# A change to a kernel

A Trainium2 kernel in raw Bass. Each change is traced through the code before it is run; then its result is given, and at the end why.

## The inputs

From the reference program:

~~~python
D_MODEL = 1024
BATCH = 1
SEQ = 512
DEPTH = 2
HEAD_DIM = 64
ROPE_DIMS = HEAD_DIM // 4
ROPE_THETA = 500000.0
Q_BLOCK = 128
CONV_W = 3
CONV_WIDTH = 512
DIFF_HEADS = 4
DIFF_V_DIM = 2 * HEAD_DIM
NSA_HEADS = 8
NSA_GROUPS = 2
NSA_HPG = NSA_HEADS // NSA_GROUPS
CMP_BLOCK = 32
CMP_STRIDE = 16
SEL_BLOCK = 64
SEL_TOPK = 16
N_LOCAL_SEL = 2
WINDOW = 512
PHI_HIDDEN = 128
BRANCH_WIDTH = 512
N_BRANCHES = 3
D_FF = 2816
ALPHA = (2 * DEPTH) ** 0.25
BETA = (8 * DEPTH) ** -0.25
LN_EPS = 1e-5
NEG = -1e30
BIG = 1e30
COL_SIZES = (CONV_WIDTH, CONV_WIDTH, CONV_WIDTH,
             DIFF_HEADS * 2 * HEAD_DIM, DIFF_HEADS * 2 * HEAD_DIM, DIFF_HEADS * DIFF_V_DIM,
             NSA_HEADS * HEAD_DIM, 6 * NSA_GROUPS * HEAD_DIM, N_BRANCHES * NSA_HEADS,
             N_BRANCHES * D_MODEL)
D_IN = sum(COL_SIZES)
SPLIT_POINTS = tuple(int(c) for c in np.cumsum(COL_SIZES)[:-1])
N_MIXERS = 2
N_A_LAYERS = (DEPTH + 1) // 2
N_B_LAYERS = DEPTH // 2
RMS_EPS = 1e-6
def setup_inputs(seed=0):
    out = dict(first_inputs(seed))
    for name, value in second_inputs(seed + 1).items():
        if name != "x":
            out[name + "_2"] = value
    return out
def setup_inputs(seed=0):
    import zlib
    import numpy as np
    out = dict(_drawn_inputs(seed))
    spreads = {}
    factors = {'diff_lambda': 2.957,
     'diff_subln': 6.569,
     'ffn_conv_b': 3.234,
     'a_gate_b_2': 8.0,
     'b_w1_2': 8.0,
     'b_w2_2': 8.0,
     'b_a0_2': 3.055,
     'b_a1_2': 3.023,
     'b_a2_2': 3.154,
     'b_gn_b_2': 8.0,
     'nsa_cmp_pos': 4.416,
     'a_conv_b_2': 3.256,
     'a_b_out_2': 3.48}
    for name, (base, spread) in spreads.items():
        noise = np.random.default_rng([zlib.crc32(name.encode()), seed]).standard_normal(out[name].shape)
        drawn = base * np.exp(spread * noise) if base else spread * noise
        out[name] = __import__('jax').numpy.asarray(drawn.astype(out[name].dtype))
    for name, factor in factors.items():
        out[name] = (out[name] * factor).astype(out[name].dtype)
    return out
~~~

## The kernel

This version passes the check below. Parts that the changes do not touch are left out, as marked.

~~~python
import concourse.bass as bass
from concourse import mybir
from concourse.alu_op_type import AluOpType as ALU
from contextlib import ExitStack
import math
import numpy as np
F32 = mybir.dt.float32
F32R = mybir.dt.float32r
ACT = mybir.ActivationFunctionType
AXX = mybir.AxisListType.X
P = 128
S = 512
# ... lines 13 to 16 left out
HD = 64
DH = 4
NH = 8
NG = 2
HPG = NH // NG
CMP_BLOCK, CMP_STRIDE = 32, 16
NCMP = (S - CMP_BLOCK) // CMP_STRIDE + 1
DFF = 2816
FT = DFF // P
# ... lines 26 to 29 left out
RING = 4
CHUNK = 8 * P
C_Z, C_DV, C_VSG, C_PHI, C_MERGE, C_WO, C_UP, C_DOWN = 28, 4, 4, 4, 36, 8, 2 * FT, 24
# ... lines 33 to 35 left out
B_PHI = B_DV0 + 1
B_DV = B_PHI + C_PHI
# ... lines 38 to 41 left out
CPL = B_DOWN + C_DOWN
# ... lines 43 to 60 left out
for _name, _n in (("ident", P), ("lane", P), ("maskneg", P), ("mean", P), ("cmask", ST * NCMP),
# ... lines 62 to 102 left out
SPL = CPL - C_PHI
def n_split(c):
    if c < CPL:
        return c if c <= B_PHI else c - C_PHI
# ... lines 107 to 142 left out
        return copy_at(l, u, i - 2)
    if u > 0:
        return copy_at(l, u - 1, HEADS_OF[u - 1] - 2 + i)
    return copy_at(l - 1, NU - 1, 2 + i) if l > 0 else None
def readers_before(l, u):
    return l * NU + (max(u - 1, 0) if UNITS[u][0] == "diff" else u)
NGATE = 3 * KT
Y_N = 12 + KT
assert NU == NGATE
B_BR = B_MERGE + NGATE
def build(nc, a, out, stop=None):
    ctx = ExitStack()
    with ctx:
        def sb(name, shape, dt=F32):
            return ctx.enter_context(nc.sbuf_tensor(name, shape, dt))
        def sem(name):
            return ctx.enter_context(nc.semaphore(name))
        ps = ctx.enter_context(nc.psum_tensor("ps", [P, 8, 512], F32))
        def both(name, shape):
            base = -(-nc.sbuf_base // 32) * 32
            whole = sb(name, shape)
            return whole, nc.alloc_sbuf_tensor_at(name + "_r", shape, F32R, offset=base)
        ARENA = 73
        arena_base = -(-nc.sbuf_base // 32) * 32
        sb("arena", [P, ARENA, S])
        def over(name, first, n, dt=F32):
            return nc.alloc_sbuf_tensor_at(name, [P, n, S], dt, offset=arena_base + first * S * 4)[:]
        ring, RL = both("ring", [P, RING, CHUNK])
        RHF, RH = both("rounded", [P, RING, CHUNK])
        X, XL = over("X", 0, KT), over("X_lo", 0, KT, F32R)
        AH = over("source_hi", 8, KT, F32R)
        XH, XHF = AH, AH.bitcast(F32)
        Z = over("Z", 16, 28)
        PROB, PT = Z[:, 0:8, :], Z[:, 8:12, :]
        Y, YL = over("Y", 44, 12), over("Y_lo", 44, 12, F32R)
        SCR = Y[:, 4:12, :]
        PAIR = [over(f"PAIR{b}", 56 + 4 * b, RING) for b in range(2)]
        YB = over("YB", 56, ST).rearrange("p t (h d) -> p t h d", h=DH)
        YC = over("YC", 60, HPG)
        DV = over("DV", 64, ST)
        def tiles(*parts):
            return [t[:, i, :] for t in parts for i in range(t.shape[1])]
# ... lines 185 to 191 stand in the diff
        G0 = tiles(over("G0_a", 68, 5), over("G0_b", 53, 3))
        GATES = G0 + tiles(over("G1_a", 64, 4), over("G1_b", 32, 4), over("G2_a", 48, 4), over("G2_b", 40, 2), over("G2_c", 52, 1)) + [RS[:]]
        M, ML = G0, tiles(over("M_lo_a", 68, 5, F32R), over("M_lo_b", 53, 3, F32R))
        MR = tiles(over("M_hi", 56, KT, F32R))
        T1 = over("T1", 60, KT)
        FH, FL, FHR = over("F", 16, FT), over("F_lo", 16, FT, F32R), over("F_hi", 16 + FT, FT, F32R)
        FHRF = FHR.bitcast(F32)
        T = over("T", 8, KT)
        N, NL = over("N", 56, KT), over("N_lo", 56, KT, F32R)
        ZL2 = over("Z_lo", 16, 28, F32R)
        HW, HL = over("H", 16, HALF), over("H_lo", 16, HALF, F32R)
        HR = over("H_hi", 16 + HALF, HALF, F32R)
        HRF = HR.bitcast(F32)
        PART = over("PART", 48, KT)
        MEMT, CST2T, RELU = over("MEM", 64, 4), over("CST2", 68, 4), over("RELU", 68, 4)
        MEM_HI, MEM_LO = over("MEM_hi", 40, 4, F32R), over("MEM_lo", 52, 4, F32R)
        VSG = sb("VSG", [P, ST, VSG_N])
        const_base = -(-nc.sbuf_base // 32) * 32
        MASK = sb("MASK", [P, 4 * P], mybir.dt.bfloat16)
        SOLVE_TMP = nc.alloc_sbuf_tensor_at("SOLVE_TMP", [P, 2 * P], F32, offset=const_base)
        GSIG = sb("GSIG", [P, ST, 3, NH])
        CST = sb("CST", [P, NCST])
        PAR = sb("PAR", [P, NPAR])
        H = sb("PHI", [P, 2, NG, NCMP])
        KCC = sb("KCC", [P, 32])
        VCC = sb("VCC", [32, NG, HD])
        CS = sb("CS", [P, ST, NH, NCMP])
        CM = sb("CM", [P, 4, ST * NH])
        AM = sb("AM", [P, 2, 4, 4])
        LAM = sb("LAM", [P, 2 * HD + 8])
        MS = sb("MS", [P, 2, ST * DH])
        LE = sb("LE", [P, 2, 2, 2, P + 2])
        def cst(name):
            c, n = CCOL[name]
            return CST[:, c:c + n]
        def par(name, i=0, n=None):
            c, m = PCOL[name]
            return PAR[:, c + i:c + (m if n is None else i + n)]
        landed = [sem(f"landed{j}") for j in range(RING)]
        used = sem("used")
        x_in = [sem(f"x_in{h}") for h in range(4)]
        cst_in = sem("cst_in")
# ... lines 234 to 241 left out
        cmp_step = sem("cmp_step")
# ... lines 243 to 262 left out
        FRONT, BACK = slice(0, CHUNK // 2), slice(CHUNK // 2, CHUNK)
# ... lines 264 to 424 left out
        def _(sp):
# ... lines 426 to 431 left out
            sp.dma_start(CST[:], a["cst"]).then_inc(cst_in, 16)
# ... lines 433 to 467 left out
        def _(pe):
            mm = nc.tensor.matmul
            def arrived(quad, j):
                pe.wait_ge(landed[j], quad * 16 + 16)
# ... lines 472 to 475 left out
            def warm(bank, n, t=CST):
                for _ in range(n):
                    mm(ps[:, bank, :], cst("mean"), t[:, 0:S], start=True, stop=True)
            def tile(t, k):
                return t[k] if isinstance(t, list) else t[:, k, :]
            def w(j, k):
                return ring[:, j, k * P:k * P + P]
# ... lines 483 to 561 left out
            def shift(l, i):
                pe.wait_ge((x1pre, x2pre)[i], l * RING + RING + 1)
                mm(ps[:, 4, :], cst("mean"), X[:, 0, :], start=True, stop=True).then_inc(ln["sums"], 1)
            def by_block(bank, src, start, stop):
                for b in range(ST):
                    ins = mm(ps[b * 32:b * 32 + 32, bank, 0:P], cst("mean")[:, 0:32], src[:, b * P:b * P + P], start=start, stop=stop)
                return ins
            def from_block(bank, src=RS):
                for b in range(ST):
                    row = cst("ident")[:, b * 32:b * 32 + 1].to_broadcast([P, P])
                    ins = mm(ps[:, bank, b * P:b * P + P], row, src[:, 0:P], start=True, stop=True)
                return ins
            def from_turned(bank):
                by = ps[:, bank, :].rearrange("p (b c s) -> p b c s", b=ST, s=32)
                for c in range(P // 32):
                    ins = mm(by[:, :, c, :], RS[:, c:c + 1].to_broadcast([P, P]), cst("ident"), start=True, stop=True)
# ... lines 578 to 617 left out
            def turn(l, u, i):
# ... lines 619 to 625 left out
                for kb in range(qi + 1):
                    ins = nc.tensor.transpose(ps[:, 4 + i % 2, kb * P:kb * P + P],
                                              PROB[:, (u % 2) * 4 + m, kb * P:kb * P + P], cst("ident"))
                ins.then_inc(at_tr, 1)
            def values(l, u):
# ... lines 631 to 634 left out
                    pe.wait_ge(cs_out, l * ST + u - U_CS + 1)
                else:
                    pe.wait_ge(at_out, l * NU + u)
                if kind == "diff":
                    for i in range(2):
                        copied(copy_at(l, u, i))
                        h, t = 2 * which + i, HEADS_BEFORE[u] + i
                        for kb in range(qi + 1):
                            ins = mm(ps[:, 6, i * P:i * P + P], PT[:, t % 4, kb * P:kb * P + P], DV[:, kb, h * P:h * P + P],
                                     start=(kb == 0), stop=(kb == qi))
                else:
                    copied(copy_at(l, u, 2))
                    copied(copy_at(l, u, 3))
                    for kb in range(qi + 1):
                        for g in range(NG):
                            c = kind * P + g * HD
                            ins = mm(ps[g * HD:g * HD + HD, 6, 0:2 * P], VSG[:, kb, c:c + HD], PT[:, 2 * g:2 * g + 2, kb * P:kb * P + P],
                                     start=(kb == 0), stop=(kb == qi))
                ins.then_inc(at_av, 1)
            for l in range(DEPTH):
                Q = l * (CPL // RING)
                W0 = l * SPL
                if l == 0:
                    pe.wait_ge(const_r, 1)
                    for _ in range(4):
                        mm(ps[:, 7, :], RS[:, 0:P], RS[:], start=True, stop=True)
                rounded, at = (src_hi, 0) if l == 0 else (ln["hi"], KT)
                high_first(W0, 0, XH, XL, rounded, at, x_ready, l * 16, 2, (zc, l * C_Z), 1 if l == 0 else RING - 1)
                with pe.Fori(1, Z_DQ // RING) as i:
                    for j in range(RING):
                        pe.wait_ge(zc, l * C_Z + i * RING + (j + 1))
                        product(W0 + i * RING + j, j, j, XH, XL)
                pe.wait_ge(cst_in, 16)
                pe.wait_ge(const_r, 2)
                for q in range(Z_DQ // RING, C_Z // RING):
                    for j in range(RING):
                        pe.wait_ge(zc, l * C_Z + q * RING + (j + 1))
                        product(W0 + q * RING + j, j, j, XH, XL)
                for j in range(RING):
                    tokens(W0 + (B_VSG + j), j, j, VSG_N, 4)
                pe.wait_ge(zc, l * C_Z + C_Z + 4)
                tokens(W0 + n_split(B_DV0), 0, 0, DH * P)
# ... lines 677 to 695 stand in the diff
                for g in range(NG):
                    mm(ps[:, 4, g * 32:g * 32 + NCMP], par("phi_w2k"), H[:, 0, g, :], start=True, stop=True)
                    ins = mm(ps[0:NCMP, 5, g * HD:g * HD + HD], H[:, 1, g, :], par("phi_w2v"), start=True, stop=True)
                ins.then_inc(cmp_step, 1)
                tokens(W0 + n_split(B_DV + 2), 3, 3, DH * P)
                pe.wait_ge(cmp_step, l * 6 + 6)
                for qi in range(ST):
                    for g in range(NG):
                        for r in range(HPG):
                            c = qi * P + r * 32
                            ins = mm(ps[:, 6 + g, c:c + NCMP], Z[g * HD:g * HD + HD, Z_NQ + r, qi * P:qi * P + P],
                                     KCC[g * HD:g * HD + HD, 0:NCMP], start=True, stop=True)
                    if qi == 2:
                        pe.wait_ge(tokc, l * 9 + 9)
                        scores(l, 0)
                ins.then_inc(cs_step, 1)
                def turn_cs(u, qi):
                    pe.wait_ge(cs_step, l * CS_STEPS + 5)
                    for i in range(2):
                        copied(copy_before(l, u, i))
                    for h in range(NH):
                        ins = nc.tensor.transpose(ps[0:NCMP, 4 + h // 4, (h % 4) * P:(h % 4) * P + P], CS[:, qi, h, :], cst("ident"))
                    ins.then_inc(cs_tr, 1)
                def values_cs(u, qi):
                    pe.wait_ge(cs_pt, l * ST + qi + 1)
                    pe.wait_ge(at_out, l * NU + u)
                    for g in range(NG):
                        ins = mm(ps[g * HD:g * HD + HD, 6, :], VCC[0:NCMP, g, :], SCR[0:NCMP, qi % 2 * 2 + g, :], start=True, stop=True)
                    ins.then_inc(cs_av, 1)
                for u in range(NU):
                    if u + 1 < NU:
                        scores(l, u + 1)
                    if U_CS <= u < U_SEL:
                        turn_cs(u, u - U_CS)
                    if u == 0:
                        pe.wait_ge(cs_step, l * CS_STEPS + 2)
                    else:
                        pe.wait_ge(sg, l * NGATE + u)
                    if UNITS[u][0] == "diff":
                        between = {KT - 2: lambda: (turn(l, u, 0), turn(l, u, 1))}
                    else:
                        between = {KT - 3: lambda: (turn(l, u, 0), turn(l, u, 1)), KT - 2: lambda: (turn(l, u, 2), turn(l, u, 3))}
# ... lines 738 to 741 left out
                def turn_diff():
# ... lines 743 to 745 left out
                    for c in range(4):
                        for t in range(ST):
                            ins = nc.tensor.transpose(ps[:, 4 + c, t * P:t * P + P], YB[:, t, c, :], cst("ident"))
# ... lines 749 to 813 left out
            def end_sums(h):
# ... lines 815 to 817 left out
                for b in blocks:
                    mm(ps[b * 32:b * 32 + 32, 5, 0:P], cst("mean")[:, 0:32], QS[:, b * P:b * P + P], start=True, stop=False)
                pe.wait_ge(rms_sq, 12 * KT + KT - 1 + h + 1)
                for b in blocks:
                    ins = mm(ps[b * 32:b * 32 + 32, 5, 0:P], cst("mean")[:, 0:32], SQ2[(KT - 1) % 2][:, b * P:b * P + P], start=False, stop=True)
                ins.then_inc(rms_var, 1)
            def end_spread(h):
# ... lines 825 to 827 left out
                for c in range(P // 32):
                    ins = mm(by[:, :, c, :], RS[rows, c:c + 1].to_broadcast([HD, P]), cst("ident")[rows, rows], start=True, stop=True)
                ins.then_inc(rms_fac, 1)
            def mem_squares():
                pe.wait_ge(scaled, 4 + KT)
                pe.wait_ge(mem_y, 1)
                mm(ps[:, 5, 0:S2], cst("mean"), MSUM, start=True, stop=True)
                for t in range(2):
                    ins = mm(ps[:, 5, S2 + t:S2 + t + 1], MSUM[:, t * P:t * P + P], cst("mean")[:, 0:1], start=True, stop=True)
                ins.then_inc(rms_var, 1)
            def mem_keys(first, c, bank, halfway=None):
                arrived((first + c) // RING, c % RING)
# ... lines 840 to 844 left out
            def gemm(first, tiles, hi, lo, free, base, src, bank=0, event=None, before=None, skewed=False, second=None, third=None, lanes=RING - 1, late=None, lag=1):
# ... lines 846 to 854 left out
                if event is not None:
                    other = (bank + RING) % 8
                    for j in range(RING):
                        if j == 1:
                            pe.wait_ge(in_add, IN_AT[event] + 1)
                            mm(ps[:, other + 3, :], cst("mean"), SQX[:, 0, :], start=True, stop=True).then_inc(rms_var, 1)
# ... lines 861 to 876 left out
            def tail(l):
# ... lines 878 to 881 left out
                def values(c):
                    half, j = c // RING, c % RING
                    pe.wait_ge(w_lo, n_split(B + c + half * C_MQ) + 1)
                    for t in range(2):
                        for e in range(2):
                            k, r = 2 * j + e, slice(e * 512, e * 512 + 512)
                            ins = three(ps[:, 6 - 2 * half + t, :], MNH[:, k, t * P:t * P + P], MNL[:, k, t * P:t * P + P],
# ... lines 889 to 908 left out
                def turned2(qi):
                    pe.wait_ge(m_p, l * ST + qi + 1)
                    for kb in range(2):
                        if 1 <= qi < ST - 1:
                            pe.wait_ge(m_pt, l * 2 * ST + 2 * (qi - 1) + kb + 1)
                        for h in range(MH):
                            ins = nc.tensor.transpose(ps[:, MEM_TURNED[qi] + kb, h * P:h * P + P],
                                                      MP[:, qi % 2, h, kb * P:kb * P + P], cst("ident"))
# ... lines 917 to 984 left out
            for c in range(C_LRU_GATE):
                half = c // 2
                pe.wait_ge(lru_dve, LRU_CONV + 4 * half + 4)
                arrived((B_LRU + C_LRU_IN + c) // RING, c)
# ... lines 989 to 994 left out
                for b in range(4):
                    k0 = half * 4 + (b // 2) * 2
# ... lines 997 to 1022 left out
            def key_tile(n, first=0, end=KT):
                c = key_chunk(n)
                if first == 0:
                    arrived(c // RING, c % RING)
# ... lines 1027 to 1036 left out
            def head_cast(bank, n):
                for b in range(ST):
                    for e in range(2):
                        own = b * 32 + 2 * n + e
                        ins = mm(ps[e * HD:e * HD + HD, bank, b * P:b * P + P], cst("ident")[:, own:own + 1].to_broadcast([P, HD]), ROWS[n // RING],
                                 start=True, stop=True)
                return ins
            def key_step(k, n):
                pe.wait_ge(mix, k + 1)
                if k == 0:
                    pe.wait_ge(rkv, n + 1)
                    arrived(B_RWKV // RING, n)
# ... lines 1049 to 1064 left out
            arrived(QL, 0)
# ... lines 1066 to 1071 left out
            arrived(QL, 1)
# ... lines 1073 to 1089 left out
            def value_tile(n, first=0, end=KT):
                c = B_V + n
                if first == 0:
# ... lines 1093 to 1095 left out
                    arrived(c // RING, c % RING)
# ... lines 1097 to 1102 left out
            arrived(QL, 2)
# ... lines 1104 to 1190 left out
            def heads(first=0, end=QU // 2):
                for i in range(first, end):
                    for e, half in ((0, 0), (1, 1), (1, 0), (0, 1)):
                        own, far = [slice(x * HD, x * HD + HD) for x in (half, 1 - half)]
                        yield i, e, 1 - half, slice(e * HD, e * HD + HD), own, far
            def turn_tokens(u):
                B, n0, t, c = unit(u)
                for i in range(QU // 2):
                    x = slice(i * P, i * P + P)
                    for src, dst in zip(TURNING, (TOK_BK[:, 0, x], TOK_BK[:, 1, x], TOK_V[:, x])):
                        ins = nc.tensor.transpose(dst, src[:, u % 2, i, c, :], cst("ident"))
# ... lines 1202 to 1277 left out
            def turn_output(u):
                pe.wait_ge(rw["yn"], u + 1)
                TURNED = turned_at(u)[0]
                for i in range(QU // 2):
                    ins = nc.tensor.transpose(TURNED[:, i::QU // 2, :], YTOK[u % 2][:, 2 * i:2 * i + 2, :].rearrange("p e x -> p (e x)"), cst("ident"))
# ... lines 1283 to 1332 left out
        def _(act):
# ... lines 1334 to 1350 left out
            def squared(l, i, n):
                at = l * 2 + i
                if n == KT - 3:
                    av(JUNK[:], cst("eps"), ACT.Sqrt)
# ... lines 1355 to 1358 left out
            def layer_norm(l, i, bias, following):
# ... lines 1360 to 1364 left out
                av(RS[:, 0:P // 32], every_block(QSUM[:, P:2 * P]), ACT.Sqrt, bias=cst("eps")).then_inc(s["act"], 1)
# ... lines 1366 to 1397 left out
            for l in range(DEPTH):
                C, Q = l * CPL, l * (CPL // RING)
                act.wait_ge(x_ready, l * 16 + 16)
                act.dma_start(PAR[:], a["par"][l]).then_inc(par_in, 16)
                for j in range(RING):
                    act.wait_ge(used, C + j + 1)
                    if j:
                        ahead(Q, j)
                    av(Z[:, j, :], ps[:, j, :], ACT.Copy).then_inc(zc, 1)
                def pairs(g):
                    first, r0, parts = ROPE_GROUPS[g]
                    act.wait_ge(zc, l * C_Z + 4 + Z_DQ + (g + 1) * RING)
                    if g < 2:
                        act.wait_ge(lam_step, l * 2 + 1)
                    else:
                        act.wait_ge(rope, l * NR + 4 * (g - 1))
                    for h in (0, HD):
                        for a in (0, ROPE_HALF):
                            src, dst = h + a, h + ROPE_HALF - a
                            act.dma_start(PAIR[g % 2][dst:dst + ROPE_HALF, :, :], Z[src:src + ROPE_HALF, first:first + RING, :]).then_inc(rot[g % 2], 16)
                def exchange():
                    act.wait_ge(rope, l * NR + R_KC + 1)
                    for r in range(2):
                        act.dma_start(SWAP[(1 - r) * HD:(1 - r) * HD + HD, :, :], Z[r * HD:r * HD + HD, Z_KC:Z_VC + 1, :]).then_inc(kv_swap, 16)
                with act.Fori(1, Z_DQ // RING) as i:
                    for j in range(RING):
                        act.wait_ge(used, C + i * RING + (j + 1))
                        ahead(Q + i, j)
                        av(Z[:, bass.ds(i * RING + j, 1), :], ps[:, j:j + 1, :], ACT.Copy).then_inc(zc, 1)
                for g in range(len(ROPE_GROUPS)):
                    q, first = Z_DQ // RING + g, ROPE_GROUPS[g][0]
                    for j in range(RING):
                        act.wait_ge(used, C + q * RING + (j + 1))
                        ahead(Q + q, j)
                        av(Z[:, first + j, :], ps[:, j, :], ACT.Copy).then_inc(zc, 1)
                        if first == Z_NQ and j == 1:
                            exchange()
                    pairs(g)
                def passed(c):
                    act.wait_ge(used, C + c + 1)
                    if not B_PHI <= c + 3 < B_DV:
                        round_chunk(Q + (c + 3) // RING, (c + 3) % RING)
                for c in range(B_VSG, B_DV0):
                    passed(c)
                for t in range(ST):
                    av(VSG[:, t, :], ps[:, 4 + t, 0:VSG_N], ACT.Copy).then_inc(tokc, 1)
                act.wait_ge(tokc, l * 9 + 4)
                av(GSIG[:].rearrange("p t b h -> p t (b h)"), VSG[:, :, 2 * P:VSG_N], ACT.Sigmoid).then_inc(tokc, 1)
# ... lines 1446 to 1452 stand in the diff
                    av(DV[:, t, :], ps[:, t, :], ACT.Copy).then_inc(tokc, 1)
                act.wait_ge(lam_step, l * 2 + 1)
                av(LAM[:, 2 * HD + 2:2 * HD + 4], LAM[:, 2 * HD:2 * HD + 2], ACT.Exp).then_inc(lam_step, 1)
                def turned(u, i):
                    W, t = (UNITS[u][1] + 1) * P, HEADS_BEFORE[u] + i
                    act.wait_ge(at_tr, l * NHEADS + t + 1)
                    if readers_before(l, u) > 0:
                        act.wait_ge(at_av, readers_before(l, u))
                    av(PT[:, t % 4, 0:W], ps[:, 4 + i % 2, 0:W], ACT.Copy).then_inc(at_pta, 1)
                def exps(u, m):
                    W = (UNITS[u][1] + 1) * P
                    if m % 2 == 0:
                        act.wait_ge(at_max, 2 * (l * NU + u) + m // 2 + 1)
                    if m == 0 and u >= 2:
                        act.wait_ge(at_av, l * NU + u - 1)
                    ins = av(PROB[:, (u % 2) * 4 + m, 0:W], ps[:, m, 0:W], ACT.Exp, bias=AM[:, u % 2, 1, m:m + 1],
                             scale=SCALE, accum_out=AM[:, u % 2, 2, m:m + 1])
                    if m % 2:
                        ins.then_inc(at_exp, 1)
                def gate(g):
                    act.wait_ge(used, C + B_MERGE + g + 1)
                    av(GATES[g], ps[:, 7, :], ACT.Tanh, scale=0.5).then_inc(sg, 1)
                    ahead(Q + (B_MERGE + g) // RING, g % RING)
                for m in range(4):
                    exps(0, m)
                for u in range(NU):
                    if U_CS <= u < U_SEL:
                        qi = u - U_CS
                        act.wait_ge(cs_tr, l * ST + qi + 1)
                        if qi >= 2:
                            act.wait_ge(cs_av, l * ST + qi - 1)
                        av(SCR[0:NCMP, 2 * (qi % 2):2 * (qi % 2) + 2, :], ps[0:NCMP, 4:6, :], ACT.Copy).then_inc(cs_pt, 1)
                    more, nsa = u + 1 < NU, UNITS[u][0] != "diff"
                    if more:
                        exps(u + 1, 0)
                        exps(u + 1, 1)
                    turned(u, 0)
                    if not nsa:
                        turned(u, 1)
                    if more:
                        exps(u + 1, 2)
                    if nsa:
# ... lines 1495 to 1501 left out
                    if U_SEL <= u < U_SEL + ST:
# ... lines 1503 to 1505 left out
                        av(SCR[:, t, :], YB[:, t].rearrange("p h d -> p (h d)"), ACT.Square).then_inc(yb_step, 1)
# ... lines 1507 to 1509 left out
                    if u == U_SEL + 8:
                        act.wait_ge(yb_step, l * 7 + 5)
                        av(MS[:, 1, :], MS[:, 0, :], ACT.Sqrt, bias=cst("eps"), scale=1.0 / P).then_inc(yb_step, 1)
# ... lines 1513 to 1523 left out
                for c in range(12):
                    act.wait_ge(used, C + B_BR + c + 1)
                    ahead(Q + (B_BR + c) // RING, c % RING)
# ... lines 1527 to 1530 left out
                last_slot(Q + B_WO // RING)
                merged_high(6, 7)
                for c in range(C_WO):
                    act.wait_ge(used, C + B_WO + c + 1)
                    if 0 < c < C_WO - 1:
                        ahead(Q + (B_WO + c) // RING, c % RING)
                    if c >= RING:
                        squared(l, 0, c)
                    if c == C_WO - 2:
                        ahead(Q + (B_WO + c + 1) // RING, (c + 1) % RING)
# ... lines 1541 to 1543 left out
                layer_norm(l, 0, "ln1_b", Q + B_UP // RING)
                def up(i, first):
                    for e in range(2):
                        act.wait_ge(up_h, l * FT + i * 2 + (e + 1))
                        for v in range(2):
                            j = 2 * e + v
                            act.wait_ge(used, C + B_UP + i * RING + (j + 1))
                            if j or not first:
                                ahead(Q + B_UP // RING + i, j)
# ... lines 1553 to 1556 left out
                        av(T1[:, 4 + e, :], T1[:, 2 * e, :], ACT.Gelu).then_inc(up_g, 1)
# ... lines 1558 to 1560 left out
                for c in range(C_DOWN):
                    act.wait_ge(used, C + (B_DOWN + c + 1))
                    if c < C_DOWN - 1:
                        ahead(Q + (B_DOWN + c) // RING, c % RING)
                    if c % 3 == 2 and c // 3 >= RING:
                        squared(l, 1, c // 3)
                    if c == C_DOWN - 2:
                        ahead(Q + (B_DOWN + c + 1) // RING, (c + 1) % RING)
# ... lines 1569 to 1571 left out
                layer_norm(l, 1, "ln2_b", Q + CPL // RING)
# ... lines 1573 to 1626 left out
            def tail(l):
# ... lines 1628 to 1631 left out
                def values_copied(half):
                    for t in range(2):
                        av(MV[:, t, half * 512:half * 512 + 512], ps[:, 6 - 2 * half + t, :], ACT.Copy,
# ... lines 1635 to 1780 left out
            for half in range(2):
                tiles = range(4 * half, 4 * half + 4)
                lru_gates(2 * half)
                act.wait_ge(lru_gate, 8 * half + 4)
# ... lines 1785 to 1787 left out
                lru_gates(2 * half + 1)
                if half:
# ... lines 1790 to 1793 left out
                if half:
                    lru_out_high(2, 3)
                for n in tiles:
                    act.wait_ge(lru_dve, KT + 8 * half + n % 4 + 1)
# ... lines 1798 to 1849 left out
            def rows_root(half):
                act.wait_ge(kk["sum"], 3 * half + 1)
                av(ROWS[half], ps[:, ROWS_BANK[half], 0:P], ACT.Sqrt).then_inc(kk["root"], 1)
# ... lines 1853 to 2023 left out
        def _(dve):
# ... lines 2025 to 2161 left out
            v.tensor_copy(MASK[:, 0:P], cst("ident"))
            v.tensor_copy(MASK[:, P:2 * P], cst("maskneg")).then_inc(const_r, 1)
            for l in range(DEPTH):
                C = l * CPL
# ... lines 2166 to 2169 left out
                tt(LAM[:, 0:2 * HD].rearrange("p (a d) -> p a d", a=2), lam4[:, :, 0, :], lam4[:, :, 1, :], ALU.mult)
                dve.drain()
                v.tensor_reduce(LAM[:, 2 * HD:2 * HD + 2], LAM[:, 0:2 * HD].rearrange("p (a d) -> p a d", a=2), AXX, ALU.add).then_inc(lam_step, 1)
                ts(LAM[:, 2 * HD + 6:2 * HD + 7], par("subln"), par("lam_keep"), None, ALU.mult)
                dve.wait_ge(zc, l * C_Z + 4 + Z_DQ)
                for c in range(4):
                    tt(SCR[:, 4 + c, :], Z[:, Z_AC + c, :], Z[:, Z_AV + c, :], ALU.mult)
                dve.drain()
                for c in range(4):
                    ts(Y[:, c, :], SCR[:, 4 + c, :], par("conv_a", 8 + c, 1), None, ALU.mult)
                for k in (1, 0):
                    dve.drain()
                    for c in range(4):
                        y = Y[:, c, 2 - k:S]
                        stt(y, SCR[:, 4 + c, 0:S - 2 + k], par("conv_a", 4 * k + c, 1), y, ALU.mult, ALU.add)
                dve.drain()
                for c in range(4):
                    tt(Y[:, c, :], Y[:, c, :], Z[:, Z_AB + c, :], ALU.mult)
                dve.drain()
                def turn(g):
                    first, r0, parts = ROPE_GROUPS[g]
                    dve.wait_ge(rot[g % 2], (l * 2 + g // 2 + 1) * 64)
                    for a, b in parts:
                        pair, z = PAIR[g % 2][:, a:b, :], Z[:, first + a:first + b, :]
                        table = lambda name: cst(name).unsqueeze(1).to_broadcast([P, b - a, S])
                        tt(pair, pair, table("sin"), ALU.mult)
                        tt(z, z, table("cos"), ALU.mult)
                        dve.drain()
                        tt(z, z, pair, ALU.add).then_inc(rope, b - a)
                for g in range(3):
                    turn(g)
                dve.wait_ge(kv_swap, l * 32 + 32)
                for kv in range(2):
                    for half in range(2):
                        p0 = PCOL["pos"][0] + kv * CMP_BLOCK + half * CMP_STRIDE
                        for g in range(NG):
                            for odd in range(2):
                                r = slice(odd * HD, odd * HD + HD)
                                src = Z[r, Z_KC + kv, :] if g == odd else SWAP[r, kv, :]
                                src = src.rearrange("p (n e two) -> p n e two", e=8, two=2)[:, half:half + NCMP, :, odd]
                                pos = PAR[r, p0 + odd:p0 + CMP_STRIDE:2].unsqueeze(1).to_broadcast([HD, NCMP, 8])
                                ins = tt(BLK[r, kv, half, :, g * NCMP:g * NCMP + NCMP].rearrange("p e n -> p n e"), src, pos, ALU.add)
                ins.then_inc(cmpin, 1)
                turn(3)
                dve.wait_ge(cmp_step, l * 6 + 3)
                v.tensor_copy(H[:], ps[:, 6, 0:2 * NB].rearrange("p (a g n) -> p a g n", a=2, g=NG)).then_inc(cmp_step, 1)
                dve.wait_ge(cmp_step, l * 6 + 5)
                for g in range(NG):
                    o = g * HD
                    v.tensor_copy(KCC[o:o + HD, 0:NCMP], ps[o:o + HD, 4, g * 32:g * 32 + NCMP])
                v.tensor_copy(VCC[0:NCMP, :, :], ps[0:NCMP, 5, 0:NG * HD].rearrange("p (g d) -> p g d", g=NG)).then_inc(cmp_step, 1)
                dve.wait_ge(lam_step, l * 2 + 2)
                tt(LAM[:, 2 * HD + 4:2 * HD + 5], LAM[:, 2 * HD + 3:2 * HD + 4], LAM[:, 2 * HD + 2:2 * HD + 3], ALU.subtract)
                dve.drain()
                tt(LAM[:, 2 * HD + 5:2 * HD + 6], LAM[:, 2 * HD + 4:2 * HD + 5], par("lam_init"), ALU.subtract)
                maxima(l, 0)
                dve.wait_ge(cs_step, l * CS_STEPS + 1)
                cm = cst("cmask").rearrange("p (t n) -> p t n", t=ST)
                cv = cst("cvalid").rearrange("p (t n) -> p t n", t=ST)
                for qi in range(ST):
                    for g in range(NG):
                        ins = tt(CS[:, qi, g * HPG:g * HPG + HPG, :],
                                 ps[:, 6 + g, qi * P:qi * P + P].rearrange("p (h n) -> p h n", h=HPG)[:, :, 0:NCMP],
                                 cm[:, qi].unsqueeze(1).to_broadcast([P, HPG, NCMP]), ALU.add)
                ins.then_inc(cs_step, 1)
                csf = CS[:].rearrange("p t h n -> p (t h) n")
                def compressed_maxima():
                    v.tensor_reduce(CM[:, 0, :], csf, AXX, ALU.max)
                    dve.drain()
                    tt(csf, csf, CM[:, 0, :].unsqueeze(2).to_broadcast([P, ST * NH, NCMP]), ALU.subtract).then_inc(cs_step, 1)
                def compressed_sums():
                    dve.wait_ge(cs_step, l * CS_STEPS + 4)
                    v.tensor_reduce(CM[:, 1, :], csf, AXX, ALU.add)
                    dve.drain()
                    v.reciprocal(CM[:, 2, :], CM[:, 1, :])
                    dve.drain()
                    dve.wait_ge(tokc, l * 9 + 5)
                    c2, c3 = [CM[:, i, :].rearrange("p (t h) -> p t h", t=ST) for i in (2, 3)]
                    tt(c3, c2, GSIG[:, :, 0, :], ALU.mult)
                    dve.drain()
                    tt(c3, c3, cv[:, :, 0:1].to_broadcast([P, ST, NH]), ALU.mult)
                    dve.drain()
                    tt(csf, csf, CM[:, 3, :].unsqueeze(2).to_broadcast([P, ST * NH, NCMP]), ALU.mult).then_inc(cs_step, 1)
                def compressed_output(qi):
                    dve.wait_ge(cs_av, l * ST + qi + 1)
                    v.tensor_copy(YC[:, :, qi * P:qi * P + P], ps[:, 6, :].rearrange("p (r t) -> p r t", r=HPG)).then_inc(cs_out, 1)
                for i in range(2):
                    factors(l, 0, i)
                maxima(l, 1)
                for u in range(NU):
                    if u == 0:
                        compressed_maxima()
# ... lines 2262 to 2275 left out
                    if U_SEL < u <= U_SEL + ST:
                        t = u - U_SEL - 1
                        dve.wait_ge(yb_step, l * 7 + t + 1)
                        ins = v.tensor_reduce(MS[:, 0, t * DH:t * DH + DH], SCR[:, t, :].rearrange("p (h d) -> p h d", h=DH), AXX, ALU.add)
# ... lines 2280 to 2574 left out
            for half in range(2):
                tiles = range(4 * half, 4 * half + 4)
                for n in tiles:
                    dve.wait_ge(lru_gate, 8 * half + 4 + n % 4 + 1)
                    tt(T[:, n, :], T[:, n, :], Z[:, 16 + n, :], ALU.mult)
                if half:
                    lru_low(0)
                for n in tiles:
                    dve.wait_ge(lru_ea, 12 * half + 4 + 2 * (n % 4) + 1)
                    stt(Z[:, 8 + n, :], N[:, n, :], 1.0, Z[:, 8 + n, :], ALU.add, ALU.mult).then_inc(lru_dve, 1)
                if half:
                    lru_low(2)
                for n0 in (4 * half, 4 * half + 2):
# ... lines 2588 to 2593 left out
                    for n in pair:
                        dve.wait_ge(lru_ea, 12 * half + 4 + 2 * (n % 4) + 2)
# ... lines 2596 to 2651 left out
            def rows_inverse(half):
                dve.wait_ge(kk["root"], 2 * half + 1)
                ts(ROWS[half], ROWS[half], 1e-12, None, ALU.max)
                dve.drain()
                v.reciprocal(ROWS[half], ROWS[half]).then_inc(kk["root"], 1)
# ... lines 2657 to 2880 left out
                if u < 2:
                    if u == 0:
                        pool.wait_ge(rw["r"], KT)
                    for b in (0, HD):
                        nc.gpsimd.memset(B["xt"][b + SUB:b + HD, :, 0:SUB], 0.0)
                    pool.drain()
                else:
                    pool.wait_ge(rw["ut"], u - 1)
                for b in range(P // SUB):
                    rows, at = slice(b * SUB, b * SUB + SUB), b % 2 * SUB
                    ins = nc.gpsimd.tensor_copy(B["xt"][rows, :, at:at + SUB], B["xd"][rows])
                ins.then_inc(rw["xtd"], 1)
                pool.wait_ge(rw["xtd"], u + 1)
            first, n = SPLIT_RUNS[3]
            remainder(n_split(first) + RING - 1, RING - 1)
            but_last_slot(first + RING, first + n, B_TAIL1 + B_MFF)
            for h in range(2):
                for i, n in enumerate((6, 2)):
                    pool.wait_ge(out_add, OUT_AT[12] * (KT - 2) + KT - 2 + 2 * h + i + 1)
                    x = X[:, n:n + 2, TOKENS[h]]
                    nc.gpsimd.tensor_tensor(x, x, N[:, n:n + 2, TOKENS[h]], ALU.add).then_inc(in_add, 1)
def _tiles(w):
    k, n = w.shape
    return w.reshape(k // P, P, n // P, P).transpose(2, 1, 0, 3)
def _blocks(w, nk):
    t = _tiles(w)
    t = np.concatenate([t, np.zeros((t.shape[0], P, nk - t.shape[2], P), w.dtype)], axis=2) if nk > t.shape[2] else t
    return t.reshape(t.shape[0], P, nk * P)
def _rows(w):
    k, n = w.shape
    full = np.zeros((k, 512), w.dtype)
    full[:, :n] = w
    return full.reshape(k // 256, 2, P, 512).transpose(0, 2, 1, 3).reshape(k // 256, P, CHUNK)
def _chunks(t):
    return t.reshape(-1, P, CHUNK) if t.shape[2] == CHUNK else \
        t.reshape(t.shape[0], P, t.shape[2] // CHUNK, CHUNK).transpose(0, 2, 1, 3).reshape(-1, P, CHUNK)
def _cols(v):
    return v.reshape(-1, P).T
def first_weights(i, l):
    w = i["w_in"][l]
    col = lambda s, n: w[:, s:s + n]
    q = col(3072, 512).reshape(D, NG, HPG, HD).transpose(0, 2, 1, 3).reshape(D, 512)
# ... lines 2923 to 2929 stand in the diff
    br = [_tiles(w_branch[b]).reshape(4, 2, P, 4 * P).transpose(0, 2, 1, 3).reshape(4, P, CHUNK) for b in range(3)]
    out += [_blocks(col(4376, 3 * D), KT), *br]
    out.append(_blocks(i["w_o"][l], KT))
    up = _blocks(i["ffn_w_up"][l], KT)
    out.append(up.reshape(2, FT, P, CHUNK).transpose(1, 0, 2, 3).reshape(2 * FT, P, CHUNK))
    out.append(_chunks(_blocks(i["ffn_w_down"][l], 24)))
    return np.concatenate(out)
def first_params(i, l):
    lam_init = 0.8 - 0.6 * math.exp(-0.3 * l)
    f = np.float32
    part = {
        "conv_a": _cols(i["conv_a_w"][l]), "subln": _cols(i["diff_subln"][l]),
        "ln1_g": _cols(i["ln1_g"][l]), "ln1_b": _cols(i["ln1_b"][l]),
        "ln2_g": _cols(i["ln2_g"][l]), "ln2_b": _cols(i["ln2_b"][l]),
        "up_w": _cols(i["ffn_conv_w"][l]), "up_b": _cols(i["ffn_conv_b"][l]),
        "pos": np.tile(i["nsa_cmp_pos"][l].transpose(2, 0, 1).reshape(HD, 2 * CMP_BLOCK), (2, 1)),
        "phi_w2k": np.tile(i["nsa_phi_w2"][l][0], (1, 2)), "phi_w2v": i["nsa_phi_w2"][l][1],
        "lam": np.tile(i["diff_lambda"][l].reshape(1, 4 * HD), (P, 1)),
        "lam_init": np.full((P, 1), lam_init, f), "lam_keep": np.full((P, 1), 1.0 - lam_init, f),
    }
    return np.concatenate([part[n] for n in PCOL], axis=1)
def second_weights(i):
    lin = lambda w: _chunks(_blocks(w, KT))
    zeros = lambda n: np.zeros((n, P, CHUNK), np.float32)
    def rows(w):
        return [_rows(w[:, h * 512:h * 512 + 512]) for h in range(2)]
    def tail(l):
        kv = i["c_w_kv_2"][l]
        up = lin(i["m_w_up_2"][l])
        down = _blocks(i["m_w_down_2"][l], F2T).reshape(KT, P, 2, 2, CHUNK).transpose(2, 0, 3, 1, 4).reshape(2, C_HDN, P, CHUNK)
        first, second = rows(kv[:, D:])
        return [first, lin(i["c_w_q_2"][l]), second, lin(i["c_w_o_2"][l]),
                up[:HALF], down[0], up[HALF:], down[1]]
    gate = i["a_gate_w_2"][0].reshape(2, 2, 2, 2, P, 2, P).transpose(1, 0, 4, 2, 5, 3, 6).reshape(4, P, CHUNK)
    keys = [lin(i["c_w_kv_2"][l][:, :D]) for l in range(2)]
    out = [lin(i["a_w_in_2"][0]), gate, keys[0], lin(i["a_w_out_2"][0]), *tail(0), keys[1]]
    key = lin(i["b_w_rkv_2"][0][1])
    out.append(key[:RING])
    thin = lambda w: w.reshape(KT, P, HD).transpose(1, 0, 2).reshape(P, KT * HD)
    out.append(np.concatenate([thin(i["b_w1_2"][0]), thin(i["b_a1_2"][0])], axis=1)[None])
    out += [lin(i["b_g1_2"][0]), np.concatenate([i["b_w2_2"][0], i["b_a2_2"][0]])[None], i["b_g2_2"][0][None],
            key[RING:], lin(i["b_w_rkv_2"][0][2]), lin(i["b_w_rkv_2"][0][0])]
# ... lines 2972 to 2995 left out
def constants():
# ... lines 2997 to 3006 left out
    t = np.arange(S).reshape(ST, P).T[:, :, None]
    valid = (np.arange(NCMP) * CMP_STRIDE + CMP_BLOCK - 1)[None, None, :] <= t
    k = np.arange(P)
    part = {
        "ident": np.eye(P, dtype=f), "lane": np.zeros((P, P), f), "maskneg": np.where(k[None, :] > k[:, None], f(NEG), f(0)),
        "mean": np.full((P, P), 1.0 / D, f), "cmask": np.where(valid, f(0), f(NEG)).reshape(P, -1),
        "cvalid": valid.astype(f).reshape(P, -1), "cos": cos, "sin": sin, "eps": np.full((P, 1), LN_EPS, f),
    }
    return np.concatenate([part[n] for n in CCOL], axis=1).astype(f)
def kernel(**inputs):
# ... lines 3017 to 3020 left out
    arrays = {
        "x": i["x"][0].T.reshape(KT, P, S).transpose(1, 0, 2),
        "weights": np.concatenate([first_weights(i, l) for l in range(DEPTH)] + [second_weights(i)]),
        "par": np.stack([first_params(i, l) for l in range(DEPTH)]),
        "cst": constants(), "par2": second_params(i), "cst2": second_constants(),
        "mem": i["mem_2"][0].T.reshape(KT, P, S2).transpose(1, 0, 2),
# ... lines 3027 to 3032 left out
    return np.ascontiguousarray(r.results[0]["out_x"].transpose(1, 0, 2).reshape(D, S).T)[None]
~~~

## The check

Each version is built for the chip and then run in the instruction-level simulator with its race detector on. The run must end, and the outputs must be finite and agree with the reference within bounds. A version can fail by a data race, a semaphore race, a deadlock, NaN or inf, wrong values, a read of memory that it has not written, or a refusal by the build. The simulator fills memory that was never written with NaN and refuses most reads of bytes that still belong to an earlier tile. The race detector takes semaphore waits and drains, with what follows from them, as order. Queue order serves between TensorE's matmuls and transposes, except in the row-tile case below; on another engine it does not order a compute instruction's write after an earlier compute instruction's read, whatever the distance. It also counts as data races, when nothing orders them, two engines on one PSUM bank and 32-partition quadrant, reads included; two matmuls from different row tiles of one tiling mode into one bank and quadrant; and two Pool instructions in which different Q7 cores both read or both write the same 16 partitions, the cores being counted from each operand's start partition. A wait on an engine's compute instruction covers its earlier compute instructions. Most reads of SBUF or PSUM bytes last written under another tensor's name are refused, padding included.

## Change 1, to the kernel above

~~~diff
--- before.py
+++ after.py
@@ -185,7 +185,7 @@
         SWAP = over("SWAP", 68, 2)
         NB = NG * NCMP
         BLK = SCR[:, 0:4, :].rearrange("p t s -> p (t s)")[:, 0:2 * 2 * 8 * NB].rearrange("p (a h e b) -> p a h e b", a=2, h=2, e=8)
-        HB = SCR[0:NB, 6, 0:2 * P].rearrange("p (a h) -> p a h", a=2)
+        HB = [SCR[kv * HD:kv * HD + NB, 6, 0:P] for kv in range(2)]
         YH = tiles(over("Y_hi_a", 28, 4, F32R), over("Y_hi", 16, 8, F32R))
         YLs = tiles(over("Y_lo_a", 44, 4, F32R), over("Y_lo_b", 24, 4, F32R), over("Y_lo_c", 36, 4, F32R))
         RS = sb("RS", [P, S])
@@ -677,19 +677,22 @@
                 pe.wait_ge(tokc, l * 9 + 4)
                 pe.wait_ge(rope, l * NR + R_NQ)
                 pe.wait_ge(cmpin, l + 1)
-                for c in range(C_PHI):
-                    kv, j = c // 2, (B_PHI + c) % RING
-                    arrived(Q + (B_PHI + c) // RING, j)
+                for half in range(2):
+                    for kv in range(2):
+                        c = B_PHI + 2 * half + kv
+                        arrived(Q + c // RING, c % RING)
                     for e in range(8):
-                        ins = mm(ps[0:NB, 4 + kv, 0:P], BLK[:, kv, c % 2, e, :], w(j, e),
-                                 start=(c % 2 == 0 and e == 0), stop=(c % 2 == 1 and e == 7))
-                    ins.then_inc(used, 1)
+                        for kv in range(2):
+                            ins = mm(ps[kv * HD:kv * HD + NB, 4 + kv, 0:P], BLK[:, kv, half, e, :], w((B_PHI + 2 * half + kv) % RING, e),
+                                     start=(half == 0 and e == 0), stop=(half == 1 and e == 7))
+                            if e == 7:
+                                ins.then_inc(used, 1)
                 warm(7, 2)
                 tokens(W0 + n_split(B_DV), 1, 1, DH * P)
                 pe.wait_ge(rope, l * NR + NR)
                 pe.wait_ge(cmp_step, l * 6 + 2)
                 for kv in range(2):
-                    ins = nc.tensor.transpose(ps[:, 6, kv * NB:kv * NB + NB], HB[:, kv, :], cst("ident")[0:NB, 0:NB])
+                    ins = nc.tensor.transpose(ps[:, 6, kv * NB:kv * NB + NB], HB[kv], cst("ident")[kv * HD:kv * HD + NB, kv * HD:kv * HD + NB])
                 ins.then_inc(cmp_step, 1)
                 tokens(W0 + n_split(B_DV + 1), 2, 2, DH * P)
                 pe.wait_ge(cmp_step, l * 6 + 4)
@@ -1446,7 +1449,7 @@
                 for c in range(B_DV0, B_DV):
                     passed(c)
                 for kv in range(2):
-                    av(HB[:, kv, :], ps[0:NB, 4 + kv, 0:P], ACT.Gelu).then_inc(cmp_step, 1)
+                    av(HB[kv], ps[kv * HD:kv * HD + NB, 4 + kv, 0:P], ACT.Gelu).then_inc(cmp_step, 1)
                 for c in range(B_DV, B_MERGE):
                     passed(c)
                 for t in range(ST):
@@ -2923,7 +2926,7 @@
     kv = col(3584, 768).reshape(D, 6, P)
     g = col(4352, 24).reshape(D, NH, 3).transpose(0, 2, 1).reshape(D, 24)
     zw = np.concatenate([col(0, 1536), col(1536, 1024), kv[:, 0], kv[:, 1], kv[:, 2], kv[:, 4], q], axis=1)
-    dv, phi = _rows(col(2560, 512)), i["nsa_phi_w1"][l].reshape(2, 2, 8, P, P).transpose(0, 1, 3, 2, 4).reshape(4, P, CHUNK)
+    dv, phi = _rows(col(2560, 512)), i["nsa_phi_w1"][l].reshape(2, 2, 8, P, P).transpose(1, 0, 3, 2, 4).reshape(4, P, CHUNK)
     out = [_chunks(_blocks(zw, KT)), _rows(np.concatenate([kv[:, 3], kv[:, 5], g], axis=1)), dv[:1], phi, dv[1:]]
     w_branch = [i["w_branch"][l][b] for b in range(3)]
     w_branch[2] = w_branch[2].reshape(NG, HPG, HD, D).transpose(1, 0, 2, 3).reshape(512, D)
~~~

### Trace

1. The diff, hunk by hunk.
- Hunk 1: `HB` becomes a list of two views of `SCR` tile 6, columns 0:P, partitions `kv * HD:kv * HD + NB`. It was partitions 0:NB, columns 0:2P.
- Hunk 2a: the phi matmuls loop half, e, kv. Output is `ps[kv * HD:kv * HD + NB, 4 + kv, 0:P]`, the chunk is `B_PHI + 2 * half + kv`, and `used` is incremented at `e == 7`.
- Hunk 2b: the transposes into bank 6 read `HB[kv]` and `cst("ident")[kv * HD:kv * HD + NB, kv * HD:kv * HD + NB]`.
- Hunk 3: the Gelu reads the moved PSUM partitions and writes `HB[kv]`; the `cmp_step` increments stay.
- Hunk 4: the host order of `phi` chunks, `transpose(1, 0, 3, 2, 4)`.

2. Numbers. NCMP = (512 − 32) // 16 + 1 = 31, NB = 2 · 31 = 62, HD = 64. kv = 0 uses partitions 0:62 and kv = 1 uses 64:126. B_VSG is followed by four chunks, so with C_Z = 28 and C_VSG = 4 the layout in `first_weights` gives B_DV0 = 32, B_PHI = 33, B_DV = 37. The phi chunks 33, 34, 35, 36 sit in ring slots 1, 2, 3, 0. The defining lines for B_VSG and B_DV0 are left out; the four slots are distinct for any B_PHI.

3. Host order. Is chunk `2 * half + kv` the weight for (kv, half)? The reshape is (2, 2, 8, P, P) = (kv, half, e, row, column), as the old loop used `kv = c // 2` and `BLK[:, kv, c % 2, e, :]`. The new permutation yields (half, kv, row, e, column), so the flat chunk index is 2·half + kv. The matmul pairs `BLK[:, kv, half, e, :]` with `w((B_PHI + 2 * half + kv) % RING, e)`: (half 0, kv 1) takes chunk 34 = old chunk (kv 1, half 0). The pairing agrees on all four.

4. Ring arrivals. Half 0 calls `arrived` for chunks 33 and 34: `landed[1]` and `landed[2]` at (Q + 8)·16 + 16. Half 1 calls it for 35 and 36: `landed[3]` at (Q + 8)·16 + 16 and `landed[0]` at (Q + 9)·16 + 16. Can waiting on two chunks before releasing one deadlock? A slot of a four-slot ring is refilled after the chunk four earlier is finished. Chunk 34 replaces chunk 30 and chunk 36 replaces chunk 32, both consumed by `tokens(...)` before this block; chunk 35 replaces 31. No phi chunk needs another phi chunk's `used`. The SP load loop is left out, so its exact wait values are not checked.

5. `used`. Four increments as before, in the order 33, 34, 35, 36. At half 0, e = 7 the kv = 0 matmul is the last reader of slot 1 and the kv = 1 matmul the last reader of slot 2. So value C + 34 still means chunk 33 is finished, and C + 35 chunk 34. The Trainium skill, "TensorE: Matmul & The Clock Gate", states that matmuls start and end in program order. `passed(c)` waits `used >= C + c + 1`; for c = 36 that is the last phi matmul, which stands before both Gelus.

6. Accumulation. kv = 0 accumulates in bank 4, quadrants 0–1; kv = 1 in bank 5, quadrants 2–3. Does the interleave let one `start=True` clear the other group's bits? The banks differ, so no. Each group has 16 matmuls, `start` at (half 0, e 0), `stop` at (half 1, e 7). An output of 62 partitions starting at 64 is a legal column tile position. Both contract over all 128 rows, so no row tiles arise here.

7. Earlier users of bank 5, partitions 64:126. `av(VSG[:, t, :], ps[:, 4 + t, 0:VSG_N], ...)` reads all 128 partitions of banks 4 to 7 and increments `tokc`; `pe.wait_ge(tokc, l * 9 + 4)` precedes the phi block and orders the write after it. Later writers: `mm(ps[0:NCMP, 5, ...])` and `mm(ps[:, 4, ...])` follow `pe.wait_ge(cmp_step, l * 6 + 4)`, which lies after both Gelu increments (1, 2), the transpose (3) and the `H` copy (4).

8. Gelu into `HB[1]` = `SCR[64:126, 6, 0:128]`. Input and output start at partition 64. These bytes are new for `HB`. Who touched them earlier? DVE writes `SCR[:, 4 + c, :]` and reads it in the convolution, followed by `dve.drain()`, and later increments `cmpin`. PE waits `cmpin >= l + 1`, then increments `used`, which ACT waits for in `passed`. The chain covers all partitions. `BLK` occupies SCR tiles 0:4 (2·2·8·62 = 1984 of 2048 elements), disjoint from tile 6. The name is `Y` for both writer and reader. The transposes wait `cmp_step >= l * 6 + 2`, so both views are written first.

9. The transposes. kv = 0 reads partitions 0:62 of `HB[0]` and of the identity; kv = 1 reads partitions 64:126 of both. `ident[64:126, 64:126]` of `np.eye(P)` is a 62×62 identity, so the values are right. The outputs are `ps[:, 6, 0:62]` and `ps[:, 6, 62:124]`: bank 6, all four quadrants, for both.

10. Are these two writes from different row tiles? The TensorE page states that the row position follows the start partition of the operands in SBUF. The first has row 0, the second row 64, both with 62 rows and 128 output partitions, so they share one tiling mode, and a transpose is a matmul in transpose mode. Before the change both started at row 0, one row tile, where queue order served. What stands between them now? The loop body is the single `ins = nc.tensor.transpose(...)` line; `ins.then_inc(cmp_step, 1)` comes only after the loop, and there is no wait or drain. The Trainium skill, "PSUM — Partial Sum Buffer", says different row tiles may not access one bank at the same time, that software must synchronise them, and that disjoint columns of one bank and quadrant still collide. The check counts exactly this pair as a data race. The compressed-score matmuls nearby, with rows `g * HD`, go to `6 + g`, one bank per row tile, and do not offer an exception. The pair is unordered in layer 0 and again in layer 1.

11. Remaining places. DVE's `v.tensor_copy(H[:], ps[:, 6, 0:2 * NB]...)` waits `cmp_step >= l * 6 + 3` and finds the same layout as before. No SBUF or PSUM space is added, and the `cmp_step` total per layer remains 6.

12. Weighing. Host order, ring waits, `used`, accumulation and the `HB` bytes close. The operands at partition 64 are legal tile positions, so a build refusal is unlikely. The one open fault is the pair of transposes from row tiles 0 and 64 into bank 6 with nothing between them, present on every schedule and met in layer 0. The forecast is a data race in the form of a PSUM bank conflict.

Verdict before the run: it fails with a data race (chance of passing: 7 in 100).

### Result

The version failed with a data race.

~~~text
PsumBankConflict: PSUM bank conflict (core 0): PE WRITE(ps) and the earlier PE WRITE(ps) both use PSUM bank 6, partitions 0-31, and nothing orders them: the earlier instruction is PE instruction #855 and engine PE is only synchronized with PE instructions through #828. PSUM collision: two Tensor Engine matmuls from different row tiles (stationary operands at SBUF partitions 0 and 64, tiling mode 64x128) write the same PSUM bank quadrant (partitions 0-127 and 0-127) without ordering. The PE array runs different row tiles of one tiling mode concurrently; on trn2 this is NRT error 1004 (PSUM_COLLISION) at 4 or more fp32 columns per matmul and silently wrong sums at 1-2 columns.
Prior Instruction I-1167 :  PE Matmult wait:S[cmp_step]>=2 out=[dt.float32@ps_set+3072:[[4096, 128], [1, 62]]] in=[dt.float32@CST_set:[[1785, 62], [1, 62]], dt.float32@Y_55_set+5120:[[6144, 62], [1, 128]]] start_tensor_calc=True stop_tensor_calc=True is_transpose=True tile_size=(64, 128) tile_position=(0, 0) 
Current Instruction I-1168 :  PE Matmult out=[dt.float32@ps_set+3134:[[4096, 128], [1, 62]]] in=[dt.float32@CST_set+114304:[[1785, 62], [1, 62]], dt.float32@Y_55_set+398336:[[6144, 62], [1, 128]]] start_tensor_calc=True stop_tensor_calc=True is_transpose=True tile_size=(64, 128) tile_position=(64, 0)  update:S[cmp_step]++1
~~~

## Trying a fix

Step 10 found this fault: #855 is the transpose of `HB[0]` (row tile 0, after `cmp_step` 2) and I-1168 that of `HB[1]` (row tile 64), both in mode 64x128 and into bank 6. Each row tile needs its own bank.

~~~diff
--- before.py
+++ after.py
@@ -693,5 +693,5 @@
                 pe.wait_ge(cmp_step, l * 6 + 2)
                 for kv in range(2):
-                    ins = nc.tensor.transpose(ps[:, 6, kv * NB:kv * NB + NB], HB[kv], cst("ident")[kv * HD:kv * HD + NB, kv * HD:kv * HD + NB])
+                    ins = nc.tensor.transpose(ps[:, 6 + kv, 0:NB], HB[kv], cst("ident")[kv * HD:kv * HD + NB, kv * HD:kv * HD + NB])
                 ins.then_inc(cmp_step, 1)
                 tokens(W0 + n_split(B_DV + 1), 2, 2, DH * P)
@@ -2216,5 +2216,5 @@
                 turn(3)
                 dve.wait_ge(cmp_step, l * 6 + 3)
-                v.tensor_copy(H[:], ps[:, 6, 0:2 * NB].rearrange("p (a g n) -> p a g n", a=2, g=NG)).then_inc(cmp_step, 1)
+                v.tensor_copy(H[:], ps[:, 6:8, 0:NB].rearrange("p a (g n) -> p a g n", g=NG)).then_inc(cmp_step, 1)
                 dve.wait_ge(cmp_step, l * 6 + 5)
                 for g in range(NG):
~~~

Row tile 0 now writes bank 6 and row tile 64 bank 7, the split that the compressed scores use. The `VSG` copy from bank 7 is ordered by `tokc`; `warm(7, 2)` is TensorE's own, in another tiling mode. The scores wait for `cmp_step` 6, after the `H` copy has read both banks. `H` keeps its order and the counts stay. The risk is a left-out use of bank 7 or a fault in the phi block hidden so far; both look small. Chance of passing: 88 in 100.

The patched version passed the check.

The patched version passed, so the run confirms that one bank per row tile clears the reported pair and that no second fault stood behind it in the check; it was not run on a chip. The patch cures the fault, adds no wait and keeps all of change 1, at the price of using bank 7 for the second transpose. The sentence before the patch that each row tile needs its own bank is too strict: a wait on the first transpose's completion before the second would also have ordered them in bank 6. Neither hunk was tested alone. The forecast's view of bank 7 rested partly on left-out lines, as it said.

## Why change 1 failed

The rule that decides the case is in the Trainium skill, "PSUM — Partial Sum Buffer": different row tiles must not write one bank and quadrant at once, and software has to keep them apart. In the passing kernel both transposes read `HB[:, kv, :]` and `cst("ident")[0:NB, 0:NB]` from partition 0, one row tile, where queue order served.

The fault is real on a chip too (not run): page and message agree on error 1004 for writes of this width.

The trace in hindsight. Step 10 decided it, with the rows 0 and 64, the shared bank 6 and the missing wait.

Steps 2 and 4 rested on left-out lines: the definitions of B_VSG and B_DV0, and the SP load loop. The patched version keeps the rest of change 1 and passed, so the check raises nothing against host order, ring waits, `used`, accumulation or the `HB` bytes. The message also shows that the build accepted the operands at partition 64.

To carry over. When a change moves the start partition of a matmul's or transpose's SBUF operands, recompute its row tile and compare it with neighbouring TensorE writes into the same bank and quadrant. Such writes from different row tiles of one tiling mode need separate banks, separate quadrants, or a wait or an explicit drain between them; disjoint columns are not enough.
